# A change to a kernel

A Trainium2 kernel in raw Bass. Each change is traced through the code before it is run; then its result is given, and at the end why.

## The inputs

From the reference program:

~~~python
D_MODEL = 1024
BATCH = 1
SEQ = 256
DEPTH = 2
PLE_DIM = 256
NSA_HEADS = 8
NSA_HEAD_DIM = 64
NSA_GROUPS = 2
NSA_Q_PER_GROUP = NSA_HEADS // NSA_GROUPS
CMP_BLOCK = 32
CMP_STRIDE = 16
CMP_HIDDEN = 4 * NSA_HEAD_DIM
SLC_BLOCK = 64
N_SELECT = 16
WINDOW = 512
Q_BLOCK = 128
RET_HEADS = 4
RET_HEAD_DIM = 128
RET_CHUNK = 128
ROPE_BASE = 10000.0
D_FF = 4 * D_MODEL
EPS = 1e-6
MASK_VALUE = -1e30
FORCE_SCORE = 1e4
NSA_Q_W = NSA_HEADS * NSA_HEAD_DIM
NSA_KV_W = NSA_GROUPS * NSA_HEAD_DIM
NSA_GATE_W = 3 * NSA_HEADS
RET_W = RET_HEADS * RET_HEAD_DIM
IN_SPLITS = (NSA_Q_W, NSA_KV_W, NSA_KV_W, NSA_KV_W, NSA_KV_W, NSA_KV_W, NSA_KV_W, NSA_GATE_W,
             RET_W, RET_W, RET_W, RET_W, D_MODEL, D_MODEL)
D_IN = sum(IN_SPLITS)
HEAD_DIM = 64
MIX_WIDTH = D_MODEL
SB_WIDTH = MIX_WIDTH // 2
SB_HEADS = SB_WIDTH // HEAD_DIM
SSM_WIDTH = MIX_WIDTH - SB_WIDTH
SSM_GROUP = 16
SSM_GROUPS = SSM_WIDTH // SSM_GROUP
SSM_STATE = 64
DSA_HEADS = MIX_WIDTH // HEAD_DIM
def setup_inputs(seed=0):
    out = dict(first_inputs(seed))
    for name, value in second_inputs(seed + 1).items():
        if name != "x":
            out[name + "_2"] = value
    return out
def setup_inputs(seed=0):
    import zlib
    import numpy as np
    out = dict(_drawn_inputs(seed))
    spreads = {}
    factors = {'nsa_q_norm': 3.943,
     'nsa_k_norm': 3.636,
     'cmp_pos_k': 6.391,
     'cmp_pos_v': 2.844,
     'norm_ple': 3.099,
     'ssm_log_dt_2': 45.424,
     'ssm_lam_re_2': 64.0,
     'ssm_lam_im_2': 41.56,
     'ssm_b_re_2': 58.056,
     'ssm_b_im_2': 51.784,
     'ssm_c_re_2': 50.904,
     'ssm_c_im_2': 56.312,
     'ssm_b_glu_2': 53.031}
    for name, (base, spread) in spreads.items():
        noise = np.random.default_rng([zlib.crc32(name.encode()), seed]).standard_normal(out[name].shape)
        drawn = base * np.exp(spread * noise) if base else spread * noise
        out[name] = __import__('jax').numpy.asarray(drawn.astype(out[name].dtype))
    for name, factor in factors.items():
        out[name] = (out[name] * factor).astype(out[name].dtype)
    return out
~~~

## The kernel

This version passes the check below. Parts that the changes do not touch are left out, as marked.

~~~python
from contextlib import ExitStack
import numpy as np
import concourse.bass as bass
from concourse import mybir
F32 = mybir.dt.float32
F32R = mybir.dt.float32r
ALU = mybir.AluOpType
ACT = mybir.ActivationFunctionType
AX_X = mybir.AxisListType.X
P = 128
S = 256
TT = S // P
D = 1024
KT = D // P
DEPTH = 2
DFF = 4 * D
FB = DFF // P
BANK = 512
SLOT = 4096
RING = 3
EPS = 1e-6
MASKED = -1e30
HEADS, DH, GROUPS = 8, 64, 2
NCMP, CMP_STRIDE, CMP_LEN, CMP_HID = 16, 16, 32, 256
Z_Q, Z_KC, Z_VC, Z_KS, Z_VS, Z_KW, Z_VW, Z_GATE = 0, 512, 640, 768, 896, 1024, 1152, 1280
Z_RQ, Z_RK, Z_RV, Z_RG, Z_MA, Z_MB, D_IN = 1304, 1816, 2328, 2840, 3352, 4376, 5400
# ... lines 27 to 29 left out
ALPHA = (2 * DEPTH) ** 0.25
# ... lines 31 to 46 left out
CONST_AT = {}
# ... lines 48 to 56 left out
        lo, hi = CONST_AT[name]
# ... lines 58 to 71 left out
    far = np.exp(lg[None, :, None] * (diff[:, None] + P))
# ... lines 73 to 96 left out
def _mlp_tiles(pre):
# ... lines 98 to 100 left out
    return order + [f"{pre}ff2.7"]
TILES = [f"in{c}" for c in range(N_IN)] + ["up_nsa", "up_ret", "out0", "out1"] + _mlp_tiles("")
TILES += ["gate0", "gate1"]
assert len(TILES) % RING == 0
HID_SLOTS = 2
def _mlp_names(pre, n, kind):
# ... lines 107 to 117 stand in the diff
TILES2 += _mlp_tiles("B.")
SPLITS = [f"in{c}" for c in range(N_IN)] + ["out0", "out1"] + _mlp_tiles("") + ["gate0", "gate1"]
SPLITS2 = ["sbo0", "sbo1"] + _mlp_tiles("A.") + ["dso0", "dso1"] + _mlp_tiles("B.")
def _places(splits):
# ... lines 122 to 128 stand in the diff
    places.update((name, first[name]) for name in splits if name in first)
    return places
PLACES, PLACES2 = _places(SPLITS), _places(SPLITS2)
def split_halves(name):
    return KT * (D_IN - (N_IN - 1) * BANK) // 2 if name == f"in{N_IN - 1}" else SLOT // 2
POOL_SPLITS = [f"in{c}" for c in range(N_IN)] + ["out0", "out1", "sbo0", "sbo1", "dso0", "dso1"]
class Signal:
    def __init__(self, sem, per_layer, start=0):
        self.sem, self.per_layer, self.start = sem, per_layer, start
# ... lines 138 to 144 left out
class Steps:
    def __init__(self, where):
        self.where, self.count, self.last = where, {}, None
    def up(self, signal, by=1):
        self.count[signal] = self.count.get(signal, 0) + by
        self.last = signal
        return signal.sem
    def at(self, signal, n):
        return self.where.value(signal, n)
    def reached(self):
        return self.at(self.last, self.last.start + self.count[self.last])
    def check(self):
        bad = {s.sem.name: (n, s.per_layer) for s, n in self.count.items() if n != s.per_layer}
        assert not bad, bad
class Line:
    def __init__(self, banks, names, ready, saved):
        self.banks, self.names, self.ready, self.saved, self.at = banks, names, ready, saved, 0
    def next(self, name):
        assert self.names[self.at] == name, (self.names[self.at], name)
        self.at += 1
        return self.banks[(self.at - 1) % 2], self.at
    def nth_save(self, name):
        return self.names.index(name) + 3
    def again(self, names):
# ... lines 169 to 179 stand in the diff
    shape[axis] = n
    return ap.broadcast_to(shape)
# ... lines 182 to 184 left out
def program(nc, ctx, I, out):
# ... lines 186 to 191 left out
    def sig(name, per_layer=0, start=0):
        return Signal(ctx.enter_context(nc.semaphore(name)), per_layer, start)
    ring = [sb(f"ring{i}", [P, SLOT]) for i in range(RING)]
    x = sb("x", [P, TT, D])
    hT = sb("hT", [P, KT, S])
    big = sb("big", [P, TT * D_IN])
    scr = sb("scr", [P, 2304])
    rows = sb("rows", [P, 2048])
    tmp = sb("tmp", [P, 2048])
    const = sb("const", [P, CONST_W])
    work = sb("work", [P, 10848])
    tiny = sb("tiny", [P, 512])
    p_sb = sb("p_sb", [P, TT, PLE])
    pT = sb("pT", [P, 2, S])
    psum = ctx.enter_context(nc.psum_tensor("psum", [P, 8 * BANK], F32))
    bank = [psum[:, b * BANK:(b + 1) * BANK] for b in range(8)]
    scores = psum[:, 4 * BANK:8 * BANK]
    K = {name: const[:, lo:hi] for name, (lo, hi) in CONST_AT.items()}
# ... lines 210 to 220 left out
    ht_hi, ht_lo = wide_digits("ht_hi"), wide_digits("ht_lo")
    HALF = SLOT // 2
# ... lines 223 to 229 stand in the diff
    def part(lo, width, pattern=None, **sizes):
        ap = work[:, lo:lo + width]
        return ap.rearrange(pattern, **sizes) if pattern else ap
# ... lines 233 to 245 left out
    for kind, j0, nj, place in W1_PARTS:
# ... lines 247 to 262 left out
    ptb = scr[:, 0:2048].rearrange("p (b t) -> p b t", t=P)
# ... lines 264 to 267 left out
    mx, sums, wts = tiny[:, 120:136], tiny[:, 136:152], tiny[:, 152:168]
# ... lines 269 to 281 left out
    act_step, dve_step, pool_step = sig("act_step", 62), sig("dve_step", 51), sig("pool_step", 23)
# ... lines 283 to 309 left out
    BATCHES = [(0, 0, 4), (1, 0, 2), (1, 2, 2)]
    def batch_heads(b):
        _, h0, nh = BATCHES[b]
        return [4 * g + h for g in range(GROUPS) for h in range(h0, h0 + nh)]
    def batch_view(b):
        keys = (BATCHES[b][0] + 1) * P
# ... lines 316 to 322 left out
    def pe_kit(pe, st, wide_, aux_, tiles, splits, places):
        tile = {"at": 0, "owed": 0}
        def mm(o, lhsT, rhs, start, stop, signal=None):
            ins = pe.matmul(o, lhsT, rhs, start=start, stop=stop)
            if signal:
                ins.then_inc(st.up(signal), 1)
            elif tile["owed"]:
                ins.then_inc(st.up(tile_used, tile["owed"]), tile["owed"])
                tile["owed"] = 0
        def tp(o, in_, n=P, signal=None):
            ins = pe.transpose(o, in_, ident[0:n, 0:n])
            if signal:
                ins.then_inc(st.up(signal), 1)
            elif tile["owed"]:
                ins.then_inc(st.up(tile_used, tile["owed"]), tile["owed"])
                tile["owed"] = 0
        def next_tile(name, k, m):
            n = tile["at"]
            assert tiles[n] == name
            pe.wait_ge(tile_in[n % RING].sem, st.at(tile_in[n % RING], 16 * (n // RING + 1)))
            tile["at"] += 1
            return w_tile(n, (k, m))
        def tile_done():
            tile["owed"] += 1
        def turn_rows(names, source, ready=None, counts=(0, 0)):
            for n, name in enumerate(names):
                t, half = divmod(n, 2)
                if ready and half == 0:
                    pe.wait_ge(ready.sem, st.at(ready, counts[t]))
                b, nth = aux_.next(name)
                pe.wait_ge(aux_.saved.sem, st.at(aux_.saved, nth))
                for k in range(4):
                    lo = (4 * half + k) * P
                    tp(b[:, k * P:(k + 1) * P], source[:, t, lo:lo + P],
                       signal=aux_.ready if k == 3 else None)
# ... lines 358 to 363 left out
        def project(fills, names, between, saved=None, counts=(0, 0)):
# ... lines 365 to 392 left out
        def units_by_tile(line, names, w, col=0):
            for n, name in enumerate(names):
                b, nth = line.next(name)
                pe.wait_ge(line.saved.sem, st.at(line.saved, nth))
                for u in range(2):
                    lo = col + (2 * n + u) * P
                    for k in range(KT):
                        mm(b[:, u * S:(u + 1) * S], w[:, k, lo:lo + P], hT[:, k, :], k == 0, k == KT - 1,
                           line.ready if u == 1 and k == KT - 1 else None)
        def wait_split(name, half):
            signal, n = lower_digits(name, splits)
            pe.wait_ge(signal.sem, st.at(signal, 2 * n + half + 1))
        def next_split(name, k, m):
            next_tile(name, k, m)
            halves = [w_hi[place][:, 0:k * m // 2].rearrange("p (k n) -> p k n", k=k // 2) for place in places[name]]
            lo = w_lo[(tile["at"] - 1) % RING][:, 0:k * m].rearrange("p (k n) -> p k n", k=k)
            return lo, lambda kk, cols_: halves[kk // (k // 2)][:, kk % (k // 2), cols_]
        def products(o, a_hi, a_lo, b_hi, b_lo, start, stop, signal):
            mm(o, a_lo, b_hi, start, False)
            mm(o, a_hi, b_lo, False, False)
            mm(o, a_hi, b_hi, False, stop, signal)
# ... lines 414 to 430 left out
        def mlp(pre, turns, between=None):
# ... lines 432 to 467 left out
            def ff2(n):
                lo, hi = next_split(f"{pre}ff2.{n}", 4, D)
                wait_split(f"{pre}ff2.{n}", 1)
                pe.wait_ge(hid_lo_ready.sem, st.at(hid_lo_ready, FB // 2 * mlp_nth(pre) + 2 * n + 2))
                for q in range(4):
                    t, c = divmod(q, 2)
                    for k in range(4):
# ... lines 475 to 477 left out
                        tok, col = slice(t * P, (t + 1) * P), slice(c * BANK, (c + 1) * BANK)
# ... lines 479 to 482 left out
                tile_done()
# ... lines 484 to 487 left out
            ff2(7)
# ... lines 489 to 495 stand in the diff
        mm, tp, next_tile, tile_done = kit.mm, kit.tp, kit.next_tile, kit.tile_done
        turn_rows, rows_by_tile = kit.turn_rows, kit.rows_by_tile
        def chunk(c, between=None):
            kit.rows_by_split(wide_, [f"c{c}t{t}" for t in range(TT)], f"in{c}", ht_split, (2, 4),
                              min(BANK, D_IN - c * BANK), between)
        def score_batch(b):
            t, h0, nh = BATCHES[b]
            view, keys = batch_view(b)
# ... lines 504 to 511 left out
        def turn_probs(b):
            pe.wait_ge(probs_ready.sem, st.at(probs_ready, b + 1))
            for n in range(4):
                bk, nth = aux_.next(f"pt{b}.{n}")
                pe.wait_ge(aux_.saved.sem, st.at(aux_.saved, nth))
                for k in range(4):
                    lo = (4 * n + k) * P
                    tp(bk[:, k * P:(k + 1) * P], rows[:, lo:lo + P], signal=aux_.ready if k == 3 else None)
        def weigh_values(b, o, last_signal):
# ... lines 521 to 542 left out
        b, nth = aux_.next("cols")
# ... lines 544 to 569 left out
        b, nth = aux_.next("hid")
# ... lines 571 to 591 left out
        b, nth = aux_.next("kcT")
# ... lines 593 to 606 left out
        b, nth = aux_.next("pcT")
# ... lines 608 to 612 left out
        o, nth = wide_.next("o0")
# ... lines 614 to 618 left out
        o, nth = wide_.next("o1")
# ... lines 620 to 650 left out
        b, nth = aux_.next("pT")
# ... lines 652 to 690 left out
        def turn(t):
            for half in range(2):
                kit.turn_token(t, half, aux_.saved, aux_.nth_save(f"out{2 * t + half}"))
# ... lines 694 to 703 left out
    def act_rsqrt(st, act, dst, src, scale, eps, signal=None, power=-0.5):
        act.activation(dst, src, ACT.Ln, bias=eps_col[eps], scale=scale).then_inc(st.up(act_step), 1)
        act.wait_ge(st.last.sem, st.reached())
        act.activation(dst, dst, ACT.Exp, scale=power).then_inc(st.up(signal or act_step), 1)
# ... lines 708 to 711 left out
    def act_norm(st, act, signal=None, power=-0.5, squares=gate_t):
        for t in range(TT):
            act.activation(squares[:, t, :], x[:, t, :], ACT.Square, accum_out=nss[:, t:t + 1]).then_inc(st.up(act_step), 1)
        act.wait_ge(st.last.sem, st.reached())
        act_rsqrt(st, act, nrr, nss, 1.0 / D, EPS, signal, power)
    def act_split(st, act, tiles, splits, name, halves=(0, 1)):
        n = tiles.index(name)
        act.wait_ge(tile_in[n % RING].sem, st.at(tile_in[n % RING], 16 * (n // RING + 1)))
        places, width = PLACES if splits is SPLITS else PLACES2, split_halves(name)
        for h in halves:
# ... lines 722 to 728 stand in the diff
                .then_inc(st.up(w_hi_ready), 1)
    def lower_digits(name, splits):
        mine = [n for n in splits if (n in POOL_SPLITS) == (name in POOL_SPLITS)]
        return (w_lo_pool if name in POOL_SPLITS else w_lo_ready), mine.index(name)
    def lower_split(st, eng, tiles, splits, name):
        for h in range(2):
            lower_half(st, eng, tiles, splits, name, h)
    def lower_half(st, eng, tiles, splits, name, h):
        n, nth = tiles.index(name), splits.index(name)
        signal, _ = lower_digits(name, splits)
# ... lines 739 to 743 left out
    def hidden_pairs(name):
        kind, _, num = name.rpartition(".")
# ... lines 746 to 770 left out
        wide_, aux_ = wide.again(WIDE), aux.again(AUX)
# ... lines 772 to 799 left out
        hid, nth = aux_.banks[aux_.names.index("hid") % 2], aux_.names.index("hid") + 1
# ... lines 801 to 812 left out
        kv, nth = aux_.banks[aux_.names.index("w2") % 2], aux_.names.index("w2") + 1
# ... lines 814 to 829 left out
        b, nth = wide_.next("o0")
# ... lines 831 to 837 left out
        b, nth = wide_.next("o1")
# ... lines 839 to 883 left out
        wide_, aux_ = wide.again(WIDE), aux.again(AUX)
        def tt(o, a, b, op):
            return dve.tensor_tensor(o, a, b, op)
        def tsc(o, a, s1, op0, s2=None, op1=None):
            return dve.tensor_scalar(o, a, s1, s2, op0, op1) if op1 else dve.tensor_scalar(o, a, s1, None, op0)
        def copy(o, a):
            return dve.tensor_copy(o, a)
# ... lines 891 to 923 left out
        def save_probs(b):
            for n in range(4):
                bk, nth = aux_.next(f"pt{b}.{n}")
                dve.wait_ge(aux_.ready.sem, st.at(aux_.ready, nth))
                copy(scr[:, n * BANK:(n + 1) * BANK], bk).then_inc(st.up(aux_.saved), 1)
        b, nth = aux_.next("cols")
# ... lines 930 to 933 left out
        b, nth = aux_.next("zc")
# ... lines 935 to 961 left out
        for n, (col, r0, nh) in enumerate(((Z_KS, 12, 2), (Z_KW, 16, 2))):
# ... lines 963 to 973 left out
        b, nth = aux_.next("k")
        dve.wait_ge(aux_.ready.sem, st.at(aux_.ready, nth))
        tsc(kT.rearrange("p k t -> p (k t)"), b, cols[:, C_K:C_K + 1], ALU.mult).then_inc(st.up(aux_.saved), 1)
        b, nth = aux_.next("hid")
# ... lines 978 to 986 left out
        b, nth = aux_.next("w2")
        dve.wait_ge(kc_ready.sem, st.at(kc_ready, 1))
        tt(vz, bc(b[:, DH:2 * DH], 1, 4), bc(K["own_rows"], 2, DH), ALU.mult).then_inc(st.up(aux_.saved), 1)
        b, nth = aux_.next("kcT")
# ... lines 991 to 1025 left out
        b, nth = aux_.next("pcT")
# ... lines 1027 to 1046 left out
        b, nth = aux_.next("pT")
# ... lines 1048 to 1207 left out
    lrr = tiny[:, 350:352]
    lmv = tiny[:, 352:356].rearrange("p (t n) -> p t n", t=TT)
    lbn = tiny[:, 356:380].rearrange("p (t n) -> p t n", t=TT)
    dqT = part(0, 2048, "p (b t) -> p b t", t=S)
    dkT = part(2048, 1024, "p (v t) -> p v t", t=S)
    dv = part(3072, 512, "p (t n) -> p t n", t=TT)
# ... lines 1214 to 1220 stand in the diff
    (P_LR, P_LI, P_Y, P_TH, P_W, P_E, P_KQ, P_RED, P_HA, P_SN, P_CS, P_SIN, P_CM1, P_COS, P_MAG, P_NR, P_T1,
# ... lines 1222 to 1231 left out
    y_placed_dve, y_placed_act, y_ready = sig("y_placed_dve"), sig("y_placed_act"), sig("y_ready")
# ... lines 1233 to 1247 stand in the diff
        return [(dst[32 * jl:32 * jl + 32, :, :, w], src[32 * w:32 * w + 32, :, jl, :]) for w in range(CH) for jl in range(4)]
# ... lines 1249 to 1301 left out
    def pe_tail(pe, st):
        wide_, aux_ = wide.again(WIDE2), aux.again(AUX2)
        kit = pe_kit(pe, st, wide_, aux_, TILES2, SPLITS2, PLACES2)
        mm, tp, next_tile, tile_done = kit.mm, kit.tp, kit.next_tile, kit.tile_done
# ... lines 1306 to 1375 left out
        b, nth = wide_.next("kk")
# ... lines 1377 to 1401 left out
        b, nth = wide_.next("sv1")
# ... lines 1403 to 1421 left out
        for half in range(2):
# ... lines 1423 to 1442 left out
        def project_and_mlp(pre, name, norm):
            kit.project([f"{pre}out{n}" for n in range(4)], [f"{name}0", f"{name}1"], lambda: turn(norm, 0))
            turn(norm, 1)
            kit.mlp(pre, 4 * (norm > 1), lambda: turn(norm + 1, 0) if norm == 1 else None)
        def turn(norm, t):
            for half in range(2):
                kit.turn_token(t, half, ln_done, 4 * (norm - 1) + 2 * t + half + 1)
# ... lines 1450 to 1453 left out
        kit.units_by_tile(wide_, ["qi"], w)
        b, nth = wide_.next("kiw")
# ... lines 1456 to 1463 left out
        def index_scores(t):
            if t == 0:
                pe.wait_ge(wide_.saved.sem, st.at(wide_.saved, wide_.nth_save("kiw")))
            else:
                pe.wait_ge(idx_relu.sem, st.at(idx_relu, 1))
            keys = (t + 1) * P
# ... lines 1470 to 1475 left out
        kit.units_by_tile(wide_, ["dk"], w)
        b, nth = wide_.next("dv")
        pe.wait_ge(wide_.saved.sem, st.at(wide_.saved, nth))
        for t in range(TT):
            for k in range(KT):
                mm(b[:, t * S:(t + 1) * S], hT[:, k, t * P:(t + 1) * P], w[:, k, S:2 * S], k == 0, k == KT - 1,
# ... lines 1482 to 1541 stand in the diff
        def save(name, dst, lo=0, hi=BANK, scale=1.0, rows_=slice(0, P), last=True):
            b, nth = wide_.next(name)
            act.wait_ge(wide_.ready.sem, st.at(wide_.ready, nth))
            act.activation(dst, b[rows_, lo:hi], ACT.Copy, scale=scale) \
                .then_inc(st.up(wide_.saved if last else act_step), 1)
            return b
# ... lines 1548 to 1550 left out
        def high(norm, t):
            for half in range(2):
                n = 2 * t + half
                act.wait_ge(turned.sem, st.at(turned, 4 * (norm - 1) + n + 1))
# ... lines 1555 to 1558 left out
        act.activation(R[P_DT], R[P_DT], ACT.Exp).then_inc(st.up(dt_ready), 1)
# ... lines 1560 to 1563 left out
        def place(dst, src, signal):
# ... lines 1565 to 1586 left out
        b, nth = wide_.next("kk")
# ... lines 1588 to 1590 left out
        for w, lo, to, n in shifts:
# ... lines 1592 to 1672 left out
        b, nth = wide_.next("kiw")
        act.wait_ge(wide_.ready.sem, st.at(wide_.ready, nth))
        act.wait_ge(kiz_zero.sem, st.at(kiz_zero, 1))
        for hl in range(4):
            act.activation(kiz[32 * hl:32 * hl + 32, hl, :], b[0:32, 0:S], ACT.Copy).then_inc(st.up(act_step), 1)
        act.activation(wi, b[:, S:S + 16], ACT.Copy, scale=IDX_DIM ** -0.5 * IDX_HEADS ** -0.5) \
            .then_inc(st.up(wide_.saved), 1)
        def index_relu(t):
            act.wait_ge(idx_ready.sem, st.at(idx_ready, t + 1))
            if t:
                act.wait_ge(idx_summed.sem, st.at(idx_summed, 1))
            n = IDX_HEADS * (t + 1) * P
            act.activation(relu_[:, 0:n], scores[:, 0:n], ACT.Relu).then_inc(st.up(idx_relu), 1)
        index_relu(0)
        b, nth = wide_.next("dk")
        act.wait_ge(wide_.ready.sem, st.at(wide_.ready, nth))
        for f in range(2):
            src = b[64 * f:64 * f + 64, :].rearrange("p (u t) -> p u t", t=S)
            for r in range(2):
                act.activation(dkT[64 * r:64 * r + 64].rearrange("p (u f) t -> p f u t", f=2)[:, f], src, ACT.Copy) \
# ... lines 1693 to 1718 stand in the diff
            high(3, t)
        act_mlp(st, act, wide_, "B.", TILES2, SPLITS2)
        for t in range(TT):
            ln_deviation(4, t)
    def dve_tail(dve, st):
        wide_, aux_ = wide.again(WIDE2), aux.again(AUX2)
        def tt(o, a, b, op):
            return dve.tensor_tensor(o, a, b, op)
        def tsc(o, a, s1, op0, s2=None, op1=None):
            return dve.tensor_scalar(o, a, s1, s2, op0, op1) if op1 else dve.tensor_scalar(o, a, s1, None, op0)
        def stt(o, a, s1, b, op0, op1):
            return dve.scalar_tensor_tensor(out=o, in0=a, scalar=s1, in1=b, op0=op0, op1=op1)
        def copy(o, a):
            return dve.tensor_copy(o, a)
# ... lines 1733 to 1739 left out
        def split_turned(names):
            for n, name in enumerate(names):
                t, half = divmod(n, 2)
                b, nth = aux_.next(name)
                dve.wait_ge(aux_.ready.sem, st.at(aux_.ready, nth))
                hi, lo = (v[:, 4 * half:4 * half + 4, t * P:(t + 1) * P] for v in (ht_hi, ht_lo))
                b4 = b.rearrange("p (k t) -> p k t", t=P)
                copy(hi, b4).then_inc(st.up(dve_step), 1)
                dve.wait_ge(st.last.sem, st.reached())
                tt(lo, b4, hi.bitcast(F32), ALU.subtract).then_inc(st.up(aux_.saved), 1)
        def add_projected(pre, t, c):
            b, nth = aux_.next(f"{pre}out{2 * t + c}")
            dve.wait_ge(aux_.ready.sem, st.at(aux_.ready, nth))
            xv = x[:, t, c * BANK:(c + 1) * BANK]
            stt(xv, xv, ALPHA, b, ALU.mult, ALU.add).then_inc(st.up(aux_.saved), 1)
# ... lines 1755 to 1759 left out
        def layer_norm(n, add, between=None, turned_first=None):
            dve.wait_ge(ln_in.sem, st.at(ln_in, 32 * n))
            for t in range(TT):
# ... lines 1763 to 1780 left out
                if t == 0 and between:
                    between()
        def low(norm, n):
            t, half = divmod(n, 2)
            hi, lo = (v[:, 4 * half:4 * half + 4, t * P:(t + 1) * P] for v in (ht_hi, ht_lo))
# ... lines 1786 to 1798 stand in the diff
        save_turned([f"A.x{n}" for n in range(4)])
# ... lines 1800 to 1823 left out
        for _ in range(8):
# ... lines 1825 to 1973 left out
        def y_out(half):
# ... lines 1975 to 1979 left out
            for dst, src in y_pieces(half)[8:16]:
                copy(dst, src).then_inc(st.up(y_placed_dve), 1)
# ... lines 1982 to 1986 left out
        for t in range(TT):
            b, nth = aux_.next(f"ao{t}")
            dve.wait_ge(aux_.ready.sem, st.at(aux_.ready, nth))
            hi, lo = (v[:, 0:4, t * P:(t + 1) * P] for v in (ht_hi, ht_lo))
            b4 = b.rearrange("p (k t) -> p k t", t=P)
            copy(hi, b4).then_inc(st.up(dve_step), 1)
            dve.wait_ge(st.last.sem, st.reached())
            tt(lo, b4, hi.bitcast(F32), ALU.subtract).then_inc(st.up(aux_.saved), 1)
        dve.wait_ge(wide_.saved.sem, st.at(wide_.saved, wide_.nth_save("glu1")))
        tt(y1, y1, ge, ALU.mult).then_inc(st.up(dve_step), 1)
        dve.wait_ge(st.last.sem, st.reached())
# ... lines 1998 to 2004 stand in the diff
            save_x(1)
        def save_x(n):
            t, half = divmod(n, 2)
            dve.wait_ge(turned.sem, st.at(turned, 4 + n + 1))
            copy(hT[:, 4 * half:4 * half + 4, t * P:(t + 1) * P],
                 scores[:, n * BANK:(n + 1) * BANK].rearrange("p (k t) -> p k t", t=P)).then_inc(st.up(x_turned), 1)
# ... lines 2011 to 2014 left out
        def top_keys(t):
            keys = (t + 1) * P
# ... lines 2017 to 2021 left out
            for h in range(1, IDX_HEADS):
                dve.wait_ge(st.last.sem, st.reached())
                stt(s, rl[:, h, :], wi[:, 8 * t + h:8 * t + h + 1], s, ALU.mult, ALU.add) \
                    .then_inc(st.up(idx_summed if h == IDX_HEADS - 1 else dve_step), 1)
            dve.wait_ge(st.last.sem, st.reached())
            d = s[:, t * P:(t + 1) * P]
            tt(d, d, K["causal"], ALU.add).then_inc(st.up(dve_step), 1)
# ... lines 2029 to 2035 left out
            dve.wait_ge(st.last.sem, st.reached())
            tsc(a, a, MASKED, ALU.add).then_inc(st.up(dve_step), 1)
# ... lines 2038 to 2080 stand in the diff
        pool.wait_ge(aux.saved.sem, st.at(aux.saved, 2))
# ... lines 2082 to 2088 stand in the diff
        sp.dma_start(x[:, :, :], I["x"][0].rearrange("(t p) n -> p t n", p=P)).then_inc(x_in.sem, 16)
        sp.dma_start(const[:, :], I["const"]).then_inc(const_in.sem, 16)
# ... lines 2091 to 2194 left out
    I = {name[3:]: nc.dram_tensor(name, a.shape, mybir.dt.from_np(a.dtype), kind="ExternalInput").ap()
         for name, a in arrays.items()}
# ... lines 2197 to 2199 left out
~~~

## The check

Each version is built for the chip and then run in the instruction-level simulator with its race detector on. The run must end, and the outputs must be finite and agree with the reference within bounds. A version can fail by a data race, a semaphore race, a deadlock, NaN or inf, wrong values, a read of memory that it has not written, or a refusal by the build. The simulator fills memory that was never written with NaN and refuses most reads of bytes that still belong to an earlier tile.

## Change 1, to the kernel above

~~~diff
--- before.py
+++ after.py
@@ -107,11 +107,10 @@
     return [f"{pre}{kind}{i}" for i in range(n)]
 WIDE2 = ["sq0", "sq1", "kk"] + [f"b4.{n}" for n in range(8)] + ["sk0", "sk1", "sv0", "sv1", "sA0", "sA1", "sB0", "sB1"]
 WIDE2 += ["glu0", "glu1"] + _mlp_names("A.", FB // 2, "f")
-WIDE2 += ["qi", "kiw", "dk", "dv", "dq0", "dq1", "dq2", "dq3", "do0", "do1", "do2", "do3"] + _mlp_names("B.", FB // 2, "f")
+WIDE2 += ["qi", "kiw", "dk", "dv", "dq0", "dq1", "dq2", "dq3", "do0", "do1", "dt0"]
+WIDE2 += ["do2", "dt1", "do3", "dt2", "do4", "dt3", "do5", "dt4", "dt5"] + _mlp_names("B.", FB // 2, "f")
 AUX2 = _mlp_names("A.", 4, "x") + ["ct0", "ct1"] + [f"bu{q}" for q in range(4)] + [f"cs{h}" for h in range(8)]
 AUX2 += ["y0", "y1", "ao0", "ao1"] + _mlp_names("A.", 4, "out")
-AUX2 += [f"pt{b}.{n}" for b in range(3) for n in range(4)] + [f"do{n}" for n in range(4)]
-AUX2 += _mlp_names("B.", 4, "out")
 TILES2 = ["sb3", "sb0", "sb1", "sb2", "glu", "sbo0", "sbo1"]
 TILES2 += _mlp_tiles("A.")
 TILES2 += ["ds3", "ds2", "ds0", "ds1", "dso0", "dso1"]
@@ -122,7 +121,8 @@
     pairs = (("work", "big"), ("tmp", "rows"))
     late = {"in0": ("work", "zb"), "in1": ("tmp", "rows"), "in2": ("work", "scr"), "in3": ("tmp", "rows"),
             "in4": ("hT", "work"), "in5": ("z0", "big"), "in6": ("scr", "zb"), "in7": ("work", "zb"),
-            "in8": ("hT", "work"), "in9": ("hT", "work"), "in10": ("hT", "work")}
+            "in8": ("hT", "work"), "in9": ("hT", "work"), "in10": ("hT", "work"),
+            "dso0": ("big", "big_a"), "dso1": ("big_b", "work")}
     first = {"ff1.0": ("scr", "z"), "A.ff1.0": ("scr", "z"), "B.ff1.0": ("scr", "z")}
     turn = [name for name in splits if name not in late]
     places = {name: late[name] if name in late else pairs[turn.index(name) % 2] for name in splits}
@@ -169,11 +169,12 @@
         return Line(self.banks, names, self.ready, self.saved)
 class Kit:
     def __init__(self, mm, tp, next_tile, tile_done, turn_rows, rows_by_tile, units_by_tile, rows_by_split, mlp, finish,
-                 turn_token, project):
+                 turn_token, project, next_split, wait_split, products):
         self.mm, self.tp, self.next_tile, self.tile_done = mm, tp, next_tile, tile_done
         self.turn_rows, self.rows_by_tile, self.units_by_tile = turn_rows, rows_by_tile, units_by_tile
         self.rows_by_split, self.mlp, self.finish = rows_by_split, mlp, finish
         self.turn_token, self.project = turn_token, project
+        self.next_split, self.wait_split, self.products = next_split, wait_split, products
 def bc(ap, axis, n):
     ap = ap.unsqueeze(axis)
     shape = list(ap.shape)
@@ -223,7 +224,8 @@
     w_hi = {name: digits(f"w_hi_{name}", buffer, lo, HALF)
             for name, buffer, lo in (("work", "work", FB * S), ("big", "big", FB * S), ("tmp", "tmp", 0),
                                      ("rows", "rows", 0), ("hT", "hT", 0), ("zb", "work", 1536), ("scr", "scr", 0),
-                                     ("z", "big", FB * S - HALF), ("z0", "big", 6 * BANK))}
+                                     ("z", "big", FB * S - HALF), ("z0", "big", 6 * BANK),
+                                     ("big_a", "big", HALF), ("big_b", "big", 2 * HALF))}
     w_lo = [digits(f"w_lo{i}", f"ring{i}", 0, SLOT) for i in range(RING)]
     rows_t = rows[:, :].rearrange("p (t n) -> p t n", t=TT)
     gate_t = scr[:, 0:TT * D].rearrange("p (t n) -> p t n", t=TT)
@@ -489,7 +491,7 @@
         def finish():
             assert tile["at"] == len(tiles) and not tile["owed"]
         return Kit(mm, tp, next_tile, tile_done, turn_rows, rows_by_tile, units_by_tile, rows_by_split, mlp, finish,
-                   turn_token, project)
+                   turn_token, project, next_split, wait_split, products)
     def pe_layer(pe, st):
         wide_, aux_ = wide.again(WIDE), aux.again(AUX)
         kit = pe_kit(pe, st, wide_, aux_, TILES, SPLITS, PLACES)
@@ -722,7 +724,8 @@
             place = places[name][h]
             earlier = [tiles.index(o) for o in splits[:splits.index(name)] if place in places[o]]
             before = [TILES.index(o) - len(TILES) for o in SPLITS if place in PLACES[o]]
-            n_used = (before + earlier)[-1] + 1 + RING
+            used = before + earlier
+            n_used = used[-1] + 1 + RING if used else 0
             if n_used > 0:
                 act.wait_ge(tile_used.sem, st.at(tile_used, n_used))
             act.activation(w_hi[place][:, 0:width], ring[n % RING][:, h * width:(h + 1) * width], ACT.Copy) \
@@ -1214,7 +1217,8 @@
     qiT = part(3584, 512, "p (b t) -> p b t", t=S)
     kiz = part(4096, 1024, "p (h t) -> p h t", t=S)
     relu_ = part(5120, 2048)
-    isc, irep, iadd = part(7168, 384), part(7552, 384), part(7936, 384)
+    isc, irep = part(7168, 384), part(7552, 384)
+    iadd = irep
     m8 = tiny[:, 470:478]
     wi = tiny[:, 480:496]
     dob = big[:, 0:2048].rearrange("p (t n) -> p t n", t=TT)
@@ -1233,15 +1237,25 @@
     ln_stats, ln_done = sig("ln_stats"), sig("ln_done")
     idx_ready, idx_relu, idx_summed = sig("idx_ready"), sig("idx_relu"), sig("idx_summed")
     kiz_zero = sig("kiz_zero")
-    dsc_ready, dsc_read, dmax_ready, dexp_ready, dprobs_ready = (sig(n) for n in (
-        "dsc_ready", "dsc_read", "dmax_ready", "dexp_ready", "dprobs_ready"))
-    DSA_BATCHES = [(0, 0, 16), (1, 0, 8), (1, 8, 8)]
-    def dsa_view(b):
-        keys = (DSA_BATCHES[b][0] + 1) * P
-        return scores.rearrange("p (i n) -> p i n", n=keys), keys
-    def slots(b):
-        _, h0, nh = DSA_BATCHES[b]
+    dsc_ready, dsc_read, dmax_ready, dexp_ready, masked = (sig(n) for n in (
+        "dsc_ready", "dsc_read", "dmax_ready", "dexp_ready", "masked"))
+    dpt_ready, dpt_saved_dve, dpt_saved_act, dhigh_ready, dso_ready = (sig(n) for n in (
+        "dpt_ready", "dpt_saved_dve", "dpt_saved_act", "dhigh_ready", "dso_ready"))
+    DSA_GROUPS = [(0, 0, 8), (1, 0, 4), (1, 4, 4), (1, 8, 4), (0, 8, 8), (1, 12, 4)]
+    logit = [rows[:, 0:1024], rows[:, 1024:2048], tmp[:, 0:1024], tmp[:, 1024:2048], big[:, 6144:7168], big[:, 7168:8192]]
+    prob = [scr[:, 0:1024], scr[:, 1024:2048], part(6144, 1024), hT[:, 0:4, :].rearrange("p a b -> p (a b)"),
+            hT[:, 4:8, :].rearrange("p a b -> p (a b)"), part(6144, 1024)]
+    dmx = tiny[:, 0:48].rearrange("p (g n) -> p g n", n=8)
+    dsums, dwts = (tiny[:, lo:lo + 32].rearrange("p (t h) -> p t h", t=TT) for lo in (48, 80))
+    def group_scores(g):
+        keys = (DSA_GROUPS[g][0] + 1) * P
+        return scores[:, 1024 * (g % 2):1024 * (g % 2) + 1024].rearrange("p (i n) -> p i n", n=keys), keys
+    def slots(g):
+        _, h0, nh = DSA_GROUPS[g]
         return [h0 + 2 * n for n in range(nh // 2)] + [h0 + 2 * n + 1 for n in range(nh // 2)]
+    def group_out(g, *tables):
+        t, h0, nh = DSA_GROUPS[g]
+        return [v[:, h0 // 2:(h0 + nh) // 2, t * P:(t + 1) * P] for v in tables]
     def y_pieces(half):
         src = ge[:, half * BANK:(half + 1) * BANK].rearrange("p (q l k) -> p q l k", q=2, l=4)
         dst = yT[:, 2 * half:2 * half + 2, :].rearrange("p q (k w) -> p q k w", w=CH)
@@ -1482,60 +1496,120 @@
                    wide_.ready if t == 1 and k == KT - 1 else None)
         tile_done()
         index_scores(1)
-        for c in range(2):
-            w = next_tile(f"ds{c}", KT, BANK)
-            kit.units_by_tile(wide_, [f"dq{2 * c}", f"dq{2 * c + 1}"], w)
-            tile_done()
-        def dsa_scores(b):
-            t, _, _ = DSA_BATCHES[b]
-            view, keys = dsa_view(b)
-            if b == 0:
+        w = next_tile("ds0", KT, BANK)
+        kit.units_by_tile(wide_, ["dq0", "dq1"], w)
+        tile_done()
+        def dsa_scores(g):
+            t, _, _ = DSA_GROUPS[g]
+            view, keys = group_scores(g)
+            if g < 2:
                 pe.wait_ge(idx_relu.sem, st.at(idx_relu, 2))
-                pe.wait_ge(wide_.saved.sem, st.at(wide_.saved, wide_.nth_save("dq3")))
+                pe.wait_ge(wide_.saved.sem, st.at(wide_.saved, wide_.nth_save("dq1")))
             else:
-                pe.wait_ge(dsc_read.sem, st.at(dsc_read, b))
-            hs = slots(b)
+                pe.wait_ge(dsc_read.sem, st.at(dsc_read, g - 1))
+            if g > 2:
+                pe.wait_ge(wide_.saved.sem, st.at(wide_.saved, wide_.nth_save("dq2" if g == 3 else "dq3")))
+            hs = slots(g)
             half = len(hs) // 2
             for n in [m + half * f for m in range(half) for f in range(2)]:
                 h = hs[n]
                 r = slice(64 * (h % 2), 64 * (h % 2) + 64)
                 mm(view[:, n, :], dqT[r, h // 2, t * P:(t + 1) * P], dkT[r, h // 4, 0:keys], True, True,
                    dsc_ready if n == len(hs) - 1 else None)
-        def dsa_probs(b):
-            pe.wait_ge(dprobs_ready.sem, st.at(dprobs_ready, b + 1))
-            for n in range(4):
-                bk, nth = aux_.next(f"pt{b}.{n}")
-                pe.wait_ge(aux_.saved.sem, st.at(aux_.saved, nth))
+        def turn_probs(g):
+            for half in range(2):
+                pe.wait_ge(dexp_ready.sem, st.at(dexp_ready, 2 * g + half + 1))
+                if g:
+                    saved = dpt_saved_act if half else dpt_saved_dve
+                    pe.wait_ge(saved.sem, st.at(saved, g))
                 for k in range(4):
-                    lo = (4 * n + k) * P
-                    tp(bk[:, k * P:(k + 1) * P], rows[:, lo:lo + P], signal=aux_.ready if k == 3 else None)
-        def dsa_values(b):
-            t, h0, nh = DSA_BATCHES[b]
-            pe.wait_ge(aux_.saved.sem, st.at(aux_.saved, aux_.nth_save(f"pt{b}.3")))
-            place = {h: n for n, h in enumerate(slots(b))}
-            for half in range(nh // 8):
-                o, nth = wide_.next(f"do{b + 1 if b else half}")
-                pe.wait_ge(wide_.saved.sem, st.at(wide_.saved, nth))
-                for hl in range(8):
-                    h = h0 + 8 * half + hl
-                    for kt in range(t + 1):
-                        last = kt == t
-                        mm(o[:, hl * DH:(hl + 1) * DH], ptb[:, place[h] * (t + 1) + kt, :],
-                           dv[:, kt, (h // 4) * DH:(h // 4 + 1) * DH], kt == 0, last,
-                           wide_.ready if last and hl == 7 else None)
+                    lo = (4 * half + k) * P
+                    tp(bank[2 + half][:, k * P:(k + 1) * P], logit[g][:, lo:lo + P], signal=dpt_ready if k == 3 else None)
+        def weigh_values(g):
+            t, h0, nh = DSA_GROUPS[g]
+            o, nth = wide_.next(f"do{g}")
+            pe.wait_ge(wide_.saved.sem, st.at(wide_.saved, nth))
+            pe.wait_ge(dpt_saved_dve.sem, st.at(dpt_saved_dve, g + 1))
+            pe.wait_ge(dpt_saved_act.sem, st.at(dpt_saved_act, g + 1))
+            place = {h: n for n, h in enumerate(slots(g))}
+            for hl in range(nh):
+                h = h0 + hl
+                for kt in range(t + 1):
+                    blk = place[h] * (t + 1) + kt
+                    mm(o[:, hl * DH:(hl + 1) * DH], prob[g][:, blk * P:(blk + 1) * P],
+                       dv[:, kt, (h // 4) * DH:(h // 4 + 1) * DH], kt == 0, kt == t,
+                       wide_.ready if kt == t and hl == nh - 1 else None)
+        def turn_out(g):
+            t, h0, nh = DSA_GROUPS[g]
+            o, nth = wide_.next(f"dt{g}")
+            pe.wait_ge(wide_.saved.sem, st.at(wide_.saved, max(nth, wide_.nth_save(f"do{g}"))))
+            for k in range(nh // 2):
+                lo = (h0 // 2 + k) * P
+                tp(o[:, k * P:(k + 1) * P], dob[:, t, lo:lo + P], signal=wide_.ready if k == nh // 2 - 1 else None)
+        def project_out(t, ks, group, between=None):
+            pe.wait_ge(wide_.saved.sem, st.at(wide_.saved, wide_.nth_save(f"dt{group}")))
+            tok = slice(t * P, (t + 1) * P)
+            for c in range(2):
+                lo, hi = dso[c]
+                kit.wait_split(f"dso{c}", ks[0] // 4)
+                for k in ks:
+                    last = k == KT - 1
+                    kit.products(scores[:, (2 * t + c) * BANK:(2 * t + c + 1) * BANK], ht_hi[:, k, tok], ht_lo[:, k, tok],
+                                 hi(k, slice(0, BANK)), lo[:, k, :], k == 0, last, dso_ready if last else None)
+                if between and c == 0:
+                    between()
+        w = next_tile("ds1", KT, BANK)
+        def query_unit(b, blk, signal=None):
+            for k in range(KT):
+                mm(b[:, blk % 2 * S:(blk % 2 + 1) * S], w[:, k, blk * P:(blk + 1) * P], hT[:, k, :], k == 0, k == KT - 1,
+                   signal if k == KT - 1 else None)
+        b, nth = wide_.next("dq2")
+        pe.wait_ge(wide_.saved.sem, st.at(wide_.saved, nth))
+        query_unit(b, 0)
         dsa_scores(0)
         dsa_scores(1)
-        dsa_probs(0)
-        dsa_values(0)
+        query_unit(b, 1, wide_.ready)
         dsa_scores(2)
-        dsa_probs(1)
-        dsa_values(1)
-        dsa_probs(2)
-        dsa_values(2)
-        pe.wait_ge(wide_.saved.sem, st.at(wide_.saved, wide_.nth_save("do3")))
-        kit.turn_rows([f"do{n}" for n in range(4)], dob)
-        pe.wait_ge(aux_.saved.sem, st.at(aux_.saved, aux_.nth_save("do3")))
-        project_and_mlp("B.", "dso", 3)
+        b, nth = wide_.next("dq3")
+        pe.wait_ge(wide_.saved.sem, st.at(wide_.saved, nth))
+        query_unit(b, 2)
+        dsa_scores(3)
+        query_unit(b, 3, wide_.ready)
+        tile_done()
+        pe.wait_ge(aux_.saved.sem, st.at(aux_.saved, aux_.nth_save(aux_.names[-1])))
+        turn_probs(0)
+        dsa_scores(4)
+        dsa_scores(5)
+        turn_probs(1)
+        weigh_values(0)
+        turn_probs(2)
+        weigh_values(1)
+        turn_out(0)
+        turn_probs(3)
+        weigh_values(2)
+        turn_out(1)
+        turn_probs(4)
+        weigh_values(3)
+        turn_out(2)
+        dso = [kit.next_split(f"dso{c}", KT, BANK) for c in range(2)]
+        pe.wait_ge(dsc_read.sem, st.at(dsc_read, 5))
+        project_out(0, range(0, 4), 0)
+        turn_probs(5)
+        weigh_values(4)
+        turn_out(3)
+        weigh_values(5)
+        turn_out(4)
+        pe.wait_ge(dsc_read.sem, st.at(dsc_read, 6))
+        project_out(1, range(0, 2), 1)
+        project_out(0, range(4, 8), 4)
+        turn_out(5)
+        project_out(1, range(2, 4), 2)
+        project_out(1, range(4, 6), 3)
+        project_out(1, range(6, 8), 5, lambda: turn(3, 0))
+        tile_done()
+        tile_done()
+        turn(3, 1)
+        kit.mlp("B.", 4)
     def act_tail(act, st):
         wide_, aux_ = wide.again(WIDE2), aux.again(AUX2)
         norm = [0]
@@ -1693,26 +1767,50 @@
                     .then_inc(st.up(wide_.saved if f == r == 1 else act_step), 1)
         save("dv", flat(dv))
         index_relu(1)
-        for n in range(4):
+        def save_dq(n):
             save(f"dq{n}", flat(dqT[:, 2 * n:2 * n + 2, :]), scale=DH ** -0.5)
-        def dsa_exp(b):
-            nh = DSA_BATCHES[b][2]
-            act.wait_ge(dmax_ready.sem, st.at(dmax_ready, b + 1))
-            e = rows[:, :].rearrange("p (i n) -> p i n", i=nh)
-            for n in range(nh):
-                act.activation(e[:, n, :], e[:, n, :], ACT.Exp, bias=mx[:, n:n + 1],
-                                     accum_out=sums[:, n:n + 1]) \
-                    .then_inc(st.up(dexp_ready if n == nh - 1 else act_step), 1)
+        def dsa_exp(g):
+            t, h0, nh = DSA_GROUPS[g]
+            act.wait_ge(dmax_ready.sem, st.at(dmax_ready, g + 1))
+            e = logit[g].rearrange("p (i n) -> p i n", i=nh)
+            for n, h in enumerate(slots(g)):
+                act.activation(e[:, n, :], e[:, n, :], ACT.Exp, bias=dmx[:, g, n:n + 1], accum_out=dsums[:, t, h:h + 1]) \
+                    .then_inc(st.up(act_step if (n + 1) % (nh // 2) else dexp_ready), 1)
+        def save_probs(g):
+            act.wait_ge(dpt_ready.sem, st.at(dpt_ready, 2 * g + 2))
+            act.activation(prob[g][:, BANK:2 * BANK], bank[3], ACT.Copy).then_inc(st.up(dpt_saved_act), 1)
+        def high_out(g):
+            n = wide_.names.index(f"dt{g}")
+            hi, = group_out(g, ht_hi)
+            act.wait_ge(wide_.ready.sem, st.at(wide_.ready, n + 1))
+            act.activation(hi, wide_.banks[n % 2][:, 0:DSA_GROUPS[g][2] * DH].rearrange("p (k t) -> p k t", t=P), ACT.Copy) \
+                .then_inc(st.up(dhigh_ready), 1)
+        save_dq(0)
+        act.wait_ge(idx_summed.sem, st.at(idx_summed, 2))
+        act_split(st, act, TILES2, SPLITS2, "dso0")
+        save_dq(1)
         dsa_exp(0)
-        dsa_o = [dob[:, 0, 0:512], dob[:, 0, 512:1024], dob[:, 1, 0:512], dob[:, 1, 512:1024]]
-        save("do0", dsa_o[0])
-        save("do1", dsa_o[1])
+        save_dq(2)
         dsa_exp(1)
-        save("do2", dsa_o[2])
         dsa_exp(2)
-        act_split(st, act, TILES2, SPLITS2, "dso0")
-        save("do3", dsa_o[3])
-        act_split(st, act, TILES2, SPLITS2, "dso1")
+        act_split(st, act, TILES2, SPLITS2, "dso1", (0,))
+        dsa_exp(3)
+        save_dq(3)
+        save_probs(0)
+        act_split(st, act, TILES2, SPLITS2, "dso1", (1,))
+        save_probs(1)
+        dsa_exp(4)
+        save_probs(2)
+        dsa_exp(5)
+        high_out(0)
+        save_probs(3)
+        high_out(1)
+        save_probs(4)
+        high_out(2)
+        save_probs(5)
+        for g in (3, 4, 5):
+            high_out(g)
+        wide_.at = wide_.names.index("B.f0")
         act_split(st, act, TILES2, SPLITS2, "B.ff1.0")
         for t in range(TT):
             ln_deviation(3, t)
@@ -1786,13 +1884,13 @@
             dve.wait_ge(ht_high.sem, st.at(ht_high, 4 * (norm > 1) + n + 1))
             tt(lo, scores[:, n * BANK:(n + 1) * BANK].rearrange("p (k t) -> p k t", t=P), hi.bitcast(F32), ALU.subtract) \
                 .then_inc(st.up(ht_split), 1)
-        def norm_and_split(pre, norm):
+        def norm_and_split(pre, norm, add):
             def first_token_done():
                 lower_half(st, dve, TILES2, SPLITS2, f"{pre}ff1.0", 0)
             def first_token_turned():
                 low(norm, 0)
                 low(norm, 1)
-            layer_norm(norm, lambda t, c: add_projected(pre, t, c), first_token_done, first_token_turned)
+            layer_norm(norm, add, first_token_done, first_token_turned)
             low(norm, 2)
             low(norm, 3)
             lower_half(st, dve, TILES2, SPLITS2, f"{pre}ff1.0", 1)
@@ -1998,7 +2096,7 @@
         copy(ht_hi[:, 4:8, :], yT).then_inc(st.up(dve_step), 1)
         dve.wait_ge(st.last.sem, st.reached())
         tt(ht_lo[:, 4:8, :], yT, ht_hi[:, 4:8, :].bitcast(F32), ALU.subtract).then_inc(st.up(y_ready), 1)
-        norm_and_split("A.", 1)
+        norm_and_split("A.", 1, lambda t, c: add_projected("A.", t, c))
         dve_mlp(st, dve, "A.", TILES2, SPLITS2)
         def first_token():
             save_x(0)
@@ -2038,43 +2136,72 @@
             dve.wait_ge(st.last.sem, st.reached())
             d = a[:, t * P:(t + 1) * P]
             tt(d, d, K["causal"], ALU.add).then_inc(st.up(dve_step), 1)
+            dve.wait_ge(st.last.sem, st.reached())
+            tt(a, a, K["rel"][:, S - keys:S], ALU.add).then_inc(st.up(masked), 1)
         top_keys(0)
         top_keys(1)
-        def logits(b):
-            t, _, nh = DSA_BATCHES[b]
-            view, keys = dsa_view(b)
-            dve.wait_ge(dsc_ready.sem, st.at(dsc_ready, b + 1))
-            if b:
-                dve.wait_ge(aux_.saved.sem, st.at(aux_.saved, aux_.nth_save(f"pt{b - 1}.3")))
-            e = rows[:, :].rearrange("p (i n) -> p i n", n=keys)
-            hs = slots(b)
-            for n, h in enumerate(hs):
+        def logits(g):
+            t, _, nh = DSA_GROUPS[g]
+            view, keys = group_scores(g)
+            dve.wait_ge(dsc_ready.sem, st.at(dsc_ready, g + 1))
+            dve.wait_ge(masked.sem, st.at(masked, 2))
+            e = logit[g].rearrange("p (i n) -> p i n", n=keys)
+            far = iadd[:, 0:P] if t == 0 else iadd[:, P:384]
+            for n, h in enumerate(slots(g)):
                 slope = float(np.float32(2.0 ** (-8.0 * (h + 1) / DSA_HEADS)))
-                stt(e[:, n, :], K["rel"][:, S - keys:S], slope, view[:, n, :], ALU.mult, ALU.add) \
+                stt(e[:, n, :], far, slope, view[:, n, :], ALU.mult, ALU.add) \
                     .then_inc(st.up(dsc_read if n == nh - 1 else dve_step), 1)
-            dve.wait_ge(st.last.sem, st.reached())
-            tt(e, e, bc(iadd[:, 0:P] if t == 0 else iadd[:, P:384], 1, nh), ALU.add).then_inc(st.up(dve_step), 1)
-            dve.wait_ge(st.last.sem, st.reached())
-            dve.tensor_reduce(mx[:, 0:nh], e, AX_X, ALU.max, negate=True).then_inc(st.up(dmax_ready), 1)
-        def probabilities(b):
-            _, _, nh = DSA_BATCHES[b]
-            _, keys = dsa_view(b)
-            dve.wait_ge(dexp_ready.sem, st.at(dexp_ready, b + 1))
-            dve.reciprocal(wts[:, 0:nh], sums[:, 0:nh]).then_inc(st.up(dve_step), 1)
-            dve.wait_ge(st.last.sem, st.reached())
-            e = rows[:, :].rearrange("p (i n) -> p i n", n=keys)
-            tt(e, e, bc(wts[:, 0:nh], 2, keys), ALU.mult).then_inc(st.up(dprobs_ready), 1)
-        for b in range(3):
-            logits(b)
-            probabilities(b)
-            if b:
-                dve.wait_ge(wide_.saved.sem, st.at(wide_.saved, wide_.nth_save(f"do{b}")))
-            for n in range(4):
-                bk, nth = aux_.next(f"pt{b}.{n}")
-                dve.wait_ge(aux_.ready.sem, st.at(aux_.ready, nth))
-                copy(scr[:, n * BANK:(n + 1) * BANK], bk).then_inc(st.up(aux_.saved), 1)
-        split_turned([f"do{n}" for n in range(4)])
-        norm_and_split("B.", 3)
+            dve.wait_ge(dve_step.sem, st.at(dve_step, dve_step.start + st.count[dve_step]))
+            dve.wait_ge(dsc_read.sem, st.at(dsc_read, g + 1))
+            dve.tensor_reduce(dmx[:, g, 0:nh], e, AX_X, ALU.max, negate=True).then_inc(st.up(dmax_ready), 1)
+        def save_probs(g):
+            dve.wait_ge(dpt_ready.sem, st.at(dpt_ready, 2 * g + 1))
+            copy(prob[g][:, 0:BANK], bank[2]).then_inc(st.up(dpt_saved_dve), 1)
+        def normalise(g):
+            t, h0, nh = DSA_GROUPS[g]
+            n = wide_.names.index(f"do{g}")
+            w = dwts[:, t, h0:h0 + nh]
+            dve.wait_ge(dexp_ready.sem, st.at(dexp_ready, 2 * g + 2))
+            dve.reciprocal(w, dsums[:, t, h0:h0 + nh]).then_inc(st.up(dve_step), 1)
+            dve.wait_ge(st.last.sem, st.reached())
+            dve.wait_ge(wide_.ready.sem, st.at(wide_.ready, n + 1))
+            tt(dob[:, t, h0 * DH:(h0 + nh) * DH].rearrange("p (h d) -> p h d", d=DH),
+               wide_.banks[n % 2][:, 0:nh * DH].rearrange("p (h d) -> p h d", d=DH), bc(w, 2, DH), ALU.mult) \
+                .then_inc(st.up(wide_.saved), 1)
+        def low_out(g):
+            n = wide_.names.index(f"dt{g}")
+            hi, lo = group_out(g, ht_hi, ht_lo)
+            dve.wait_ge(dhigh_ready.sem, st.at(dhigh_ready, g + 1))
+            tt(lo, wide_.banks[n % 2][:, 0:DSA_GROUPS[g][2] * DH].rearrange("p (k t) -> p k t", t=P), hi.bitcast(F32),
+               ALU.subtract).then_inc(st.up(wide_.saved), 1)
+        for g in range(4):
+            logits(g)
+        save_probs(0)
+        logits(4)
+        save_probs(1)
+        logits(5)
+        normalise(0)
+        save_probs(2)
+        normalise(1)
+        low_out(0)
+        save_probs(3)
+        normalise(2)
+        low_out(1)
+        save_probs(4)
+        normalise(3)
+        low_out(2)
+        save_probs(5)
+        normalise(4)
+        low_out(3)
+        normalise(5)
+        low_out(4)
+        low_out(5)
+        def add_sparse(t, c):
+            n = 2 * t + c
+            dve.wait_ge(dso_ready.sem, st.at(dso_ready, n + 1))
+            xv = x[:, t, c * BANK:(c + 1) * BANK]
+            stt(xv, xv, ALPHA, scores[:, n * BANK:(n + 1) * BANK], ALU.mult, ALU.add).then_inc(st.up(dve_step), 1)
+        norm_and_split("B.", 3, add_sparse)
         dve_mlp(st, dve, "B.", TILES2, SPLITS2)
         layer_norm(4, lambda t, c: add_mlp(4, t, c))
     def pool_tail(pool, st):
@@ -2082,7 +2209,10 @@
         for v in (cd0, b4, ca4, near.rearrange("p j w m -> p (j w) m"), states[:, :, :, 0:1].rearrange("p r j k -> p (r j) k"),
                   magtab[:, :, 0:1]):
             pool.memset(v, 0.0).then_inc(st.up(zeroed), 1)
-        for name in ("sbo0", "sbo1", "dso0", "dso1"):
+        for name in ("sbo0", "sbo1"):
+            lower_split(st, pool, TILES2, SPLITS2, name)
+        pool.wait_ge(masked.sem, st.at(masked, 2))
+        for name in ("dso0", "dso1"):
             lower_split(st, pool, TILES2, SPLITS2, name)
     @block.sync
     def _(sp):
~~~

### Trace

1. The diff, in order.
 - WIDE2 now holds do0..do5 interleaved with dt0..dt5; AUX2 now ends at A.out3.
 - dso0 splits into ("big","big_a"), dso1 into ("big_b","work"); two new w_hi aliases of `big`.
 - Kit exports next_split, wait_split and products.
 - act_split tolerates an empty list of users.
 - iadd becomes irep.
 - Six groups replace three batches, with logit, prob, dmx, dsums and dwts tables and new semaphores.
 - PE, ACT and DVE sequences for sparse attention are rewritten; the projection accumulates in scores banks 4–7.
 - norm_and_split takes `add`; Pool waits for `masked` before lowering dso.

2. Places. With FB*S = 8192 and HALF = 2048, big_a is big[2048:4096], big_b is [4096:6144] and "big" is [8192:10240]. dob is [0:2048]; logit[4] and logit[5] are [6144:7168] and [7168:8192]. None of these overlap. Adding two names to `late` shifts `turn` by two, so the pair parity of the B tiles is unchanged. "work" is work[8192:10240]; the old iadd at 7936..8320 would have met it, and the new one ends at 7936.

3. Does big_a, with `n_used = 0`, overwrite live A data? ACT first passes `act.wait_ge(idx_summed.sem, st.at(idx_summed, 2))`, which follows index matmuls that PE issued after A's MLP. B.ff1.0's "z" half is big[6144:8192], over logit[4] and logit[5]. That split is issued after `high_out(5)`, whose dt5 follows turn_probs(5) on PE. The Trainium skill's tensor page says matmuls complete in program order, so this closes.

4. The iadd alias. The visible tail works in place on `a`: add MASKED, add causal, then `tt(a, a, K["rel"][:, S - keys:S], ALU.add)`. The lines that form `a` from irep are left out. The ranges 0:128 and 128:384 are kept apart in logits. Per head, `far * slope + score` gives rel*slope + score for kept keys, and at most about -1e30/256 for masked ones, so exp still gives zero. `masked` ≥ 2 precedes every read.

5. Scores banks. Group g uses banks 4,5 when even and 6,7 when odd. For g=0 there are 8 slots of 128: even heads take slots 0–3 (bank 4), odd heads slots 4–7 (bank 5). For g=5, 4 slots of 256 split the same way. Rows 0–63 and 64–127 thus never share a bank here; the PSUM page of the Trainium skill says that different row tiles are not able to access the same bank at the same time. Reuse: g=2 waits dsc_read 1, g=5 waits 4, both meaning group g-2 was read. Query blocks: g≤2 use heads 0–7 (dq0, dq1); g=3 uses heads 8–11 (dq2); g=4 and g=5 wait for dq3. Each wait matches.

6. Probabilities. exp increments dexp_ready twice per group, at n = nh/2-1 and nh-1; turn_probs waits 2g+half+1. Banks 2 and 3 are first taken after A.out3 is saved (`aux_.names[-1]`), then after dpt_saved_dve or dpt_saved_act reaches g. DVE copies bank 2 at dpt_ready 2g+1 and ACT bank 3 at 2g+2. Block place*(t+1)+kt agrees with the transposed layout.
 prob[2] and prob[5] share work[6144:7168]; writes for g=5 follow turn_probs(5), which PE issues after weigh_values(2). prob[3] and prob[4] lie in hT, whose last readers, the query units, precede turn_probs(0).

7. Can wide_.saved, raised by ACT and then DVE, be met by the wrong increment? ACT's last one is dq3. PE waits for it in dsa_scores(4), before weigh_values(0), and normalise(0) needs do0 ready. DVE's order is do0, do1, dt0, do2, dt1, do3, dt2, do4, dt3, do5, dt4, dt5, exactly WIDE2; PE's ready order is the same. turn_out(0) waits for do0 saved through `max(nth, ...)`; the same bank is do0's. For dt5, index-2 is do5, the very group needed. The two incrementers are ordered.

8. Deadlock, early part. PE dsa_scores(0) needs dq1; ACT saves it after splitting dso0, whose ring slot was ds2's, released on a following unsignalled matmul. dso1's slot was ds0's, released inside query_unit(b,0). ACT's save_dq(2) follows dsa_exp(0), while PE signals dq2 after scores 0 and 1. dsa_scores(3) needs dq2, which only needs exp(0). save_dq(3) follows exp(3), whose scores precede query_unit(b,3).

9. Deadlock, late part. project_out(0,0..3,0) waits for dt0; low_out(0) needs high_out(0), after dsa_exp(5); dsa_scores(5) was issued earlier. turn_probs(5) needs save_probs(4), which follows low_out(1) and high_out(1), both fed by turn_out(1). weigh_values(5) needs save_probs(5), after low_out(2) and high_out(2), fed by turn_out(2). project_out(0,4..8,4) needs normalise(5), low_out(4) and high_out(4) only, so turn_out(5) may follow it. No cycle appears.

10. Projection. t=0 takes banks 4,5 after dsc_read 5 (group 4 read); t=1 takes 6,7 after dsc_read 6. Group 0 covers k 0–3, group 4 k 4–7; groups 1, 2, 3, 5 cover pairs 0–1, 2–3, 4–5, 6–7. start is k==0 and stop k==7, one accumulation per bank, so interleaving clears no other bank's bits. wait_split uses ks[0]//4: half 0 for k<4, half 1 above; Pool lowers only after ACT's high digits.
 dso_ready reaches 1, 2, 3, 4 in the order 2t+c+1 expects. turn(3,0) writes banks 4,5 after ln_done, behind add_sparse(0,·), while t=1 uses ht columns 128:256.

11. Ring at the end. B.ff1.0 uses ds1's slot, released in turn_probs(0), so the DVE lower_half before turn(3,1) cannot wait on dso's release. Later B splits into "big" or "work" find dso0 or dso1 in `earlier`; the two owed increments leave on turn(3,1).

12. Small items. normalise reads one PSUM operand; dsums is indexed by head and dwts likewise. dmx, dsums and dwts occupy tiny[0:112]; other owners of that range are left out, as are ht_hi's storage and layer_norm's wait after `add`. add_sparse sets st.last to dve_step, which a reached() wait accepts. ACT resets `wide_.at` to B.f0.

13. Weighing. No fault follows from the printed lines. The riskiest new access is the mixed use of the wide banks by PE, ACT and DVE; `pe.wait_ge(wide_.saved.sem, st.at(wide_.saved, max(nth, ...)))` with the matching WIDE2 order closes it. The in-place iadd is the remaining doubt, resting on left-out lines. The forecast is that the version should pass.

Verdict before the run: it passes the check (chance of passing: 82 in 100).

### Result

The version failed with a data race.

~~~text
RaceCondition: Single-core race (core 0)
READ(work) without proper synchronization with prior op WRITE(work) which is Activation instruction #682, but this READ is only synchronized with Activation instructions through #679.
Prior Instruction I-8147 : ACT Activation wait:S[wide_ready]>=150 out=[dt.float32@work_set:[[10848, 128], [1, 512]]] in=[dt.float32@psum_set+512:[[4096, 128], [1, 512]], 0, 1, 0] func=ActivationFunctionType.Relu  update:S[wide_saved]++1
Current Instruction I-8149 : ACT Activation wait:S[wide_saved]>=140 out=[dt.float32@work_set:[[10848, 128], [1, 512]]] in=[dt.float32@work_set:[[10848, 128], [1, 512]], 0, 1, 0] func=ActivationFunctionType.Square  update:S[act_step]++1
~~~

## Trying a fix

The race is inside ACT: Square I-8149 reads the 512 columns of `work` that Relu I-8147 wrote, waiting `wide_saved>=140`. The Relu waits `wide_ready>=150`. Saves run two ahead of ready counts (`nth_save` is index + 3), so its own increment makes 152. The wait is 12 short. `reached()` uses `st.count`, which holds only ACT's increments. The change moved twelve saves, do0 to do5 in `normalise` and dt0 to dt5 in `low_out`, to DVE. ACT's `wide_.at = wide_.names.index("B.f0")` skips their names but not their count. A repair can add those twelve to ACT's count before the B saves; beside that line, one entry corrects all of them. DVE's printed `reached()` waits follow a fresh `dve_step` increment, so they need nothing.

~~~diff
--- before.py
+++ after.py
@@ -1812,4 +1812,5 @@
             high_out(g)
         wide_.at = wide_.names.index("B.f0")
+        st.count[wide_.saved] += 2 * len(DSA_GROUPS)
         act_split(st, act, TILES2, SPLITS2, "B.ff1.0")
         for t in range(TT):
~~~

Six groups with two DVE saves each make 12, so the Square should wait for 152, which the Relu itself reaches; later B saves shift equally. No deadlock should follow: PE takes each wide bank by absolute position, so DVE's saves precede the B matmuls. The entry emits no instruction and leaves `st.last` alone. The remaining risk is a fault hidden behind the first one, in B's MLP, its buffer reuse over `big`, or the final values. Chance of passing: 85 in 100.

The patched version passed the check.

The pass confirms the count and that no second fault lay behind it in the simulator; the patched version was not run on a chip. The patch cures the fault and gives up nothing of the change. "The change moved twelve saves" is false: ACT had issued only do0 to do3, and the rest are new. Not every printed DVE `reached()` wait follows `dve_step`: in `top_keys` one follows `idx_summed`. DVE alone raises that too, so nothing there needs mending. The ACT code that issues the Relu and the Square is left out, so the try took it from the message that the Square's wait comes from `reached()`; the pass after a change to `st.count` alone bears that out.

## Why change 1 failed

By the printed `Steps` code, `reached()` knows only increments issued through its own object. It is a full target only while no other engine raises that semaphore, or where the others' increments are added to the count, as the patch does; the old tail met the first condition, as ACT issued the do saves itself.

Chip harm is unclear and not run. The Trainium skill's vector page calls same-engine reads after writes unsafe without a semaphore, but its one ScalarE case is an accumulator output used as the next op's `scale`.

The trace in hindsight. Step 12 passed over the place: "ACT resets `wide_.at` to B.f0." It took one counter for the whole of ACT's bookkeeping and never asked what `st.count[wide_.saved]` held after the jump.

Step 7 came close and also stopped short. It said of wide_.saved that "ACT's last one is dq3", which is false: the B MLP saves follow on ACT, as the reset to B.f0 itself shows. It tested the order of the two incrementers, which holds, but not the absolute value that ACT computes afterwards.

`Steps` is printed in full, so the shortfall in the count could be found before any run; the wait that uses it is in left-out lines and is shown only by the message. Step 13's riskiest access was the right semaphore, closed by the wrong argument: list order says nothing about `reached`.

To carry over. When another engine begins to raise a semaphore, by increments moved to it or by new ones, recompute every wait whose target comes from a per-engine count, such as `reached()`, and not only the waits indexed by name.
